# A change to a kernel

A Trainium2 kernel in raw Bass. Each change is traced through the code before it is run; then its result is given, and at the end why.

## The inputs

From the reference program:

~~~python
D_MODEL = 1024
BATCH = 1
SEQ = 1024
DEPTH = 1
MLA_HEADS = 8
QK_NOPE = 64
QK_ROPE = 32
V_HEAD = 64
Q_LORA = 256
KV_LORA = 128
ROPE_THETA = 10000.0
Q_BLOCK = 128
MLA_WIDTH = MLA_HEADS * V_HEAD
RWKV_HEADS = 8
RWKV_HEAD = 64
RWKV_WIDTH = RWKV_HEADS * RWKV_HEAD
DECAY_LORA = 64
A_LORA = 64
GATE_LORA = 128
GN_EPS = 64e-5
N_BRANCHES = 2
MIX_WIDTH = MLA_WIDTH + RWKV_WIDTH
FFN_HIDDEN = 2816
CONV_WIDTH = 3
NORM_EPS = 1e-6
MLA_COLS = Q_LORA + KV_LORA + QK_ROPE
RWKV_COLS = 3 * RWKV_WIDTH + A_LORA + 2 * DECAY_LORA + 2 * GATE_LORA
GATE_COLS = N_BRANCHES * D_MODEL
IN_COLS = MLA_COLS + RWKV_COLS + GATE_COLS
N_MIXERS = 4
D_FF = 4 * D_MODEL
RMS_EPS = 1e-6
CONV_KERNEL = 31
SHORT_CONV = 3
FOX_HEADS = 16
FOX_HEAD_DIM = D_MODEL // FOX_HEADS
GLA_HEADS = 4
GLA_DK = D_MODEL // 2
GLA_DV = D_MODEL
GLA_DK_HEAD = GLA_DK // GLA_HEADS
GLA_DV_HEAD = GLA_DV // GLA_HEADS
GLA_GATE_RANK = 16
GLA_TAU = 16.0
GLA_CHUNK = 64
_drawn_inputs = setup_inputs
def setup_inputs(seed=0):
    out = dict(first_inputs(seed))
    for name, value in second_inputs(seed + 1).items():
        if name != "x":
            out[name + "_2"] = value
    return out
def setup_inputs(seed=0):
    import zlib
    import numpy as np
    out = dict(_drawn_inputs(seed))
    spreads = {}
    factors = {'b_gate': 3.178,
     'q_a_norm_g': 8.0,
     'kv_a_norm_g': 8.0,
     'qn_norm_g': 8.0,
     'qr_norm_g': 8.0,
     'kn_norm_g': 8.0,
     'kr_norm_g': 8.0,
     'w2': 64.0,
     'a0': 14.144,
     'ln_x_b': 30.069,
     'ffn_conv_b': 19.98,
     'a_b_in_2': 67.212,
     'a_conv_b_2': 59.531,
     'a_ln_b_2': 86.914,
     'a_b_out_2': 60.801,
     'a2': 3.703,
     'k_k': 24.317,
     'k_a': 8.0,
     'r_k': 4.833,
     'ln_x_g': 8.0,
     'norm_ffn_g': 5.502,
     'mix_norm_2': 26.4,
     'mlp_norm_2': 3.738,
     'a_ln_g_2': 32.294}
    for name, (base, spread) in spreads.items():
        noise = np.random.default_rng([zlib.crc32(name.encode()), seed]).standard_normal(out[name].shape)
        drawn = base * np.exp(spread * noise) if base else spread * noise
        out[name] = __import__('jax').numpy.asarray(drawn.astype(out[name].dtype))
    for name, factor in factors.items():
        out[name] = (out[name] * factor).astype(out[name].dtype)
    return out
~~~

## The kernel

This version passes the check below. Parts that the changes do not touch are left out, as marked.

~~~python
import math
import numpy as np
import concourse.bass as bass
from concourse import mybir
F32 = mybir.dt.float32
F32R = mybir.dt.float32r
I32 = mybir.dt.int32
OP = mybir.AluOpType
AF = mybir.ActivationFunctionType
AX = mybir.AxisListType.X
S = 1024
KB = 1024
KAPPA = math.exp(-0.5)
VC = {}
def _vcols():
    at = 0
# ... lines 17 to 25 left out
CC = {}
def _ccols():
    at = 0
# ... lines 29 to 37 left out
    same = (t[:, None] // 64) == (t[None, :] // 64)
    c[:, CC["ident"]:CC["ident"] + 128] = np.eye(128)
    c[:, CC["ones"]:CC["ones"] + 128] = 1.0
    c[:, CC["id64"]:CC["id64"] + 64] = np.tile(np.eye(64), (2, 1))
# ... lines 42 to 75 left out
TILES = (0, 7, 1, 6, 2, 5, 3, 4)
ATT = 0.49
# ... lines 78 to 80 left out
    def up(self, *key):
        self.n += 1
        if self.fixed:
            assert self.value[key] == self.n, (self.sem.name, key)
        else:
            assert key not in self.value, (self.sem.name, key)
            self.value[key] = self.n
        return self.sem, 1
    def by(self, *key):
        return self.sem, self.value[key] if self.fixed else 1
# ... lines 91 to 94 left out
class Landings:
    def __init__(self, nc, name, n):
        self.sems, self.value, self.k, self.fixed = [nc.alloc_semaphore(f"{name}{i}") for i in range(n)], {}, 0, False
    def up(self, *key):
        i, self.k = self.k, self.k + 1
        at = (self.sems[i % len(self.sems)], 16 * (i // len(self.sems) + 1))
        if self.fixed:
            assert self.value[key][1] == at[1], key
        else:
            assert key not in self.value, key
            self.value[key] = at
        return at[0], 16
    def before(self):
        return [(self.sems[self.k % len(self.sems)], 16 * (self.k // len(self.sems)))] if self.k >= len(self.sems) else []
    def by(self, *key):
        return self.value[key] if self.fixed else (self.sems[0], 16)
# ... lines 111 to 119 left out
        self.aps, self.free, self.k, self.at = aps, [[] for _ in aps], 0, {}
    def take(self, key, *empties):
        i, self.k = self.k % len(self.aps), self.k + 1
        before, self.free[i], self.at[key] = self.free[i], list(empties), i
        return self.aps[i], [sig.by(*k) for sig, *k in before]
    def bank(self, *key):
        return self.aps[self.at.get(key, 0)]
# ... lines 127 to 129 left out
    def then_inc(self, sem, n):
        pass
    def wait_ge(self, sem, n):
        pass
# ... lines 134 to 137 left out
def build(nc, A, out):
    base = -(-nc.sbuf_base // 64) * 64
    def sb(name, kb, shape, dt=F32):
        return nc.alloc_sbuf_tensor_at(name, shape, dt, offset=base + int(kb * 1024))
# ... lines 142 to 155 left out
    ps = nc.alloc_psum_tensor("ps", [128, 4096], F32)
    bank = [ps[:, 512 * i:512 * (i + 1)] for i in range(8)]
# ... lines 158 to 167 left out
    def K(name, n, o=0):
        return cc[:, CC[name] + o:CC[name] + o + n]
    def vec(name, i=0, p0=0, p1=128):
        return vc[p0:p1, VC[name] + i:VC[name] + i + 1]
    ident, ones = K("ident", 128), K("ones", 128)
# ... lines 173 to 579 left out
        for m, src in enumerate((QN, KN)):
# ... lines 581 to 740 left out
    NF = 10
    rwf = dram("rwf", [8, 128, NF * 512])
# ... lines 743 to 745 left out
    t_pre, v_pre, a_pre, g_pre, d_f = signals("t_pre"), signals("v_pre"), signals("a_pre"), signals("g_pre"), landings("d_f", 8)
    LO = (("a", 0, 128, 0, 0), ("yf", 0, 128, 0, 4), ("yb", 0, 64, 1, 1), ("gf", 0, 128, 2, 2), ("gb", 0, 128, 3, 3))
    def row(name):
# ... lines 749 to 756 left out
    def pre_pe(e):
        empty = {"r": (a_pre, "r"), "k": (v_pre, "k"), "v": (a_pre, "v"), "a": (v_pre, "a0"), "yf": (v_pre, "w0f"),
# ... lines 759 to 827 left out
    def pre_pool(e):
        for n in range(8):
# ... lines 830 to 838 left out
            e.tensor_tensor(w[:, 5, :], w[:, 4, :], row("r_k"), OP.mult).then_inc(*g_pre.up(n, "rkr"))
            e.wait_ge(*v_pre.by(n, "bonus"))
            e.tensor_tensor(f[:, 5, :], w[:, 6, :], row("ln_b"), OP.add).then_inc(*g_pre.up(n, "bonus"))
            e.wait_ge(*g_pre.by(n, "bonus"))
            e.wait_ge(*a_pre.by(n, "wb"))
            e.dma_start(rwf[TILES[n]], f[:, :, :].rearrange("p f c -> p (f c)")).then_inc(*d_f.up(n))
# ... lines 845 to 849 left out
    L2 = [[sb(f"L2{d}{i}", ((164, 170), (148, 176))[d][i], [128, 3, 512]) for i in range(2)] for d in range(2)]
    wring = banks(bank[0:4])
    t_w, v_w, a_w, g_w = ([signals(f"{x}_w{d}") for d in range(2)] for x in "tvag")
    d_l, d_n, d_ob = ([landings(f"{x}{d}", n) for d in range(2)] for x, n in (("d_l", 4), ("d_n", 9), ("d_ob", 1)))
    d_lng = landings("d_lng", 1)
    v_ini = signals("v_ini")
    class Way:
        def __init__(x, d, kb, kx, ky, kz):
            x.sghi = sb(f"sghi{d}", kb + 0, [128, 512], F32R)
            x.sglo = sb(f"sglo{d}", kb + 2, [128, 512], F32R)
# ... lines 860 to 895 stand in the diff
            return ap.rearrange("p (g s b) -> p g s b", s=2, b=b_)[:, :, s, :]
        return ap.rearrange("p h (g s b) -> p h g s b", s=2, b=b_)[:, :, :, s, :]
    def packed(ap, lev):
        return ap[:, 0:256].rearrange("p (h g b) -> p h g b", h=8, b=1 << lev)
    def wfields(d, s):
# ... lines 901 to 917 stand in the diff
            e.wait_ge(*t_w[d].by(s - 1, "D"))
# ... lines 919 to 933 stand in the diff
            b1 = wtake(e, d, s, "cum1", (a, s, "E3"))
            b2 = wtake(e, d, s, "D", (a, s, "eD"))
            for n, ap in enumerate((b0, b1)):
                e.matmul(ap, trir[:, 2 * d + n, :], x.sghi[:, :], start=True, stop=False)
                m = e.matmul(ap, trir[:, 2 * d + n, :], x.sglo[:, :], start=False, stop=True)
            m.then_inc(*t.up(s, "cum"))
# ... lines 940 to 997 stand in the diff
                ap = wtake(e, d, s, "X4", (v, s, "X", 4))
                for i in range(8):
                    for cc_ in range(2):
                        m = e.matmul(ap[cols(cc_), 32 * i:32 * (i + 1)], x.XT[cols(cc_), i, :],
                                     part(Y[cols(cc_), i, :], lev, d), start=True, stop=True)
                m.then_inc(*t.up(s, "X4"))
            ap = wtake(e, d, s, ("XT", lev), (v, s, "XT", lev))
            for i in range(8):
                for cc_ in range(2):
# ... lines 1007 to 1133 stand in the diff
            if s:
                e.wait_ge(*d_n[d].by(s - 1, "st"))
# ... lines 1136 to 1156 stand in the diff
            e.wait_ge(*t.by(s, "Y", lev))
# ... lines 1158 to 1165 stand in the diff
                e.tensor_tensor(Xs, packed(wring.bank(d, s, "X4"), lev), Xs, OP.add).then_inc(*v.up(s, "X", 4))
# ... lines 1167 to 1237 stand in the diff
            e.tensor_tensor(x.Os[:, :], x.Os[:, :], lng[:, :], OP.mult).then_inc(*g.up(s, "Oln"))
            e.wait_ge(*g.by(s, "Oln"))
            e.wait_ge(*d_l[d].by(s, "v"))
            e.wait_ge(*d_l[d].by(s, "g"))
            e.tensor_tensor(x.Os[:, :], x.Os[:, :], bon, OP.add).then_inc(*g.up(s, "Ob"))
            e.wait_ge(*g.by(s, "Ob"))
            e.tensor_tensor(x.Os[:, :], x.Os[:, :], gd, OP.mult).then_inc(*g.up(s, "Og"))
            e.wait_ge(*g.by(s, "Og"))
# ... lines 1246 to 1254 stand in the diff
            e.wait_ge(*d_n[d].by(s, "st"))
            e.wait_ge(*t_w[d].by(s, "SC", 1))
# ... lines 1257 to 1262 stand in the diff
    Vh = [sb(f"Vh{i}", 32 + 2 * i, [128, 8, 64]) for i in range(2)]
    Oh = [sb(f"Oh{i}", 36 + 2 * i, [64, 512]) for i in range(2)]
    st_m = sb("st_m", 40, [128, 64])
# ... lines 1266 to 1274 left out
    def vh_sp(e, h):
        if h >= 2:
            e.wait_ge(*t_at.by("O", 8 * h - 9))
# ... lines 1278 to 1330 left out
    def att_act(e, u, c):
# ... lines 1332 to 1345 left out
        elif u and u % 2 == 0:
# ... lines 1347 to 1349 left out
            e.wait_ge(*t_at.by("O", w))
            if k >= 2 and g % 2 == 0:
                e.wait_ge(*d_oa.by(k - 2))
            e.activation(Oh[k % 2][:, 256 * (g % 2):256 * (g % 2) + 256], bank[7][0:64, 0:256], AF.Copy).then_inc(*a_at.up("O", w))
    def att_pool(e, u, c):
        if c == 1 and u and u % 4 == 0:
# ... lines 1356 to 1358 left out
            e.wait_ge(*a_at.by("O", w))
            e.dma_start(oas[h // 2, 64 * (h % 2):64 * (h % 2) + 64, 512 * (g // 2):512 * (g // 2) + 512],
                        Oh[k % 2][:, :]).then_inc(*d_oa.up(k))
    def att_sp(e, u, c):
        if c == 0 and u < 64 and u >= 8:
            h, j = u // 8, u % 8
            if j == 1 and h < 7:
# ... lines 1366 to 1393 stand in the diff
        e.wait_ge(*a_pre.all())
        e.wait_ge(*g_pre.all())
    def stored(e):
        for w in d_f.all():
            e.wait_ge(*w)
    def scan_pe(e):
        e.wait_ge(*v_pre.all())
        e.wait_ge(*a_pre.all())
        e.wait_ge(*v_ini.by("S", 1))
        scan(e, w_pe, att_pe)
    def scan_dve(e):
# ... lines 1405 to 1411 stand in the diff
        stored(e)
        scan(e, w_act, att_act)
    def scan_pool(e):
        pre_over(e)
        stored(e)
        scan(e, w_pool, att_pool)
    def scan_sp(e):
# ... lines 1419 to 1426 stand in the diff
            qk_sp(e, h)
            vh_sp(e, h)
        scan(e, w_sp, att_sp)
    def scan_over(e):
        for d in range(2):
            e.wait_ge(*t_w[d].all())
            e.wait_ge(*v_w[d].all())
            e.wait_ge(*a_w[d].all())
            e.wait_ge(*g_w[d].all())
            for w in d_ob[d].all():
# ... lines 1437 to 1534 left out
    def mix_pe(e):
# ... lines 1536 to 1546 left out
        for n in range(8):
# ... lines 1548 to 1550 left out
            W, c0_, c1_ = weights(p, 8), 128 * (n % 2), 128 * (n % 2) + 128
# ... lines 1552 to 1569 left out
        for (p, n0), key, empty in zip(names, tiles, empties):
# ... lines 1571 to 1605 left out
    def down_pe(e, p, t, v, b):
        panel_pe(e, p)
        W = weights(p, 2)
# ... lines 1609 to 1620 left out
    def ffn_pe(e):
        for blk in range(11):
            for k in range(2):
# ... lines 1624 to 1626 left out
                W = weights(p, 8)
# ... lines 1628 to 1698 left out
    Y = sb("Yc", 152, [128, 8, S])
# ... lines 1700 to 1705 left out
    NV_ = 31 - NPE
# ... lines 1707 to 1717 left out
    def conv_pe(e):
        for ch in range(8):
            p = PIX[f"ci{ch}"]
            panel_pe(e, p)
            W = weights(p, 8)
# ... lines 1723 to 1779 left out
    def conv_act(e):
        e.wait_ge(*v_h.by(2, "lo", 7))
        n = 0
        for ch in range(8):
# ... lines 1784 to 1787 left out
            if ch == 7:
                for k in range(NPE):
                    if k >= 2:
                        e.wait_ge(*t_cv.by("taps", 7, k - 2))
                    e.activation(dl[k % 2][:, :], ident, AF.Copy,
                                 scale=vec("a_conv_w", 31 * 7 + NV_ + k)).then_inc(*a_cv.up("dg", 7, k))
# ... lines 1794 to 1798 left out
            for q in range(1, NV_):
# ... lines 1800 to 1802 left out
                e.activation(pp[q % 2][:, :], u[:, CUT + q:S + q], AF.Copy,
                             scale=vec("a_conv_w", 31 * ch + q)).then_inc(*a_cv.up("tap", ch, q))
            panels_after(panel_act, e, PIX[f"ci{ch}"])
            if ch < 7:
                for k in range(NPE):
                    if ch:
                        e.wait_ge(*t_cv.by("taps", ch - 1, k))
                    e.activation(dg[k][:, :], ident, AF.Copy,
                                 scale=vec("a_conv_w", 31 * ch + NV_ + k)).then_inc(*a_cv.up("dg", ch, k))
# ... lines 1812 to 1843 left out
                e.tensor_tensor(Y[:, ch, :], Y[:, ch, :], mrs, OP.subtract).then_inc(*v_ln.up("Y", ch))
# ... lines 1845 to 1848 left out
            e.tensor_scalar(mrs[:, hs(h)], ring.bank("var", h), 1.0 / KB, 1e-6, OP.mult, OP.add).then_inc(*v_ln.up("var", h))
# ... lines 1850 to 1862 left out
            e.tensor_tensor(Y[:, ch, :], Y[:, ch, :], mrs, OP.subtract).then_inc(*g_ln.up("Y", ch))
# ... lines 1864 to 2089 left out
    def cols(name, i, v):
        V[:v.shape[0], VC[name] + i] = v
# ... lines 2092 to 2129 left out
    R = wi[:, 416:2400]
# ... lines 2131 to 2183 left out
~~~

## The check

Each version is built for the chip and then run in the instruction-level simulator with its race detector on. The run must end, and the outputs must be finite and agree with the reference within bounds. A version can fail by a data race, a semaphore race, a deadlock, NaN or inf, wrong values, a read of memory that it has not written, or a refusal by the build. The simulator fills memory that was never written with NaN and refuses most reads of bytes that still belong to an earlier tile.

## Change 1, to the kernel above

~~~diff
--- before.py
+++ after.py
@@ -860,36 +860,41 @@
             x.BT = sb(f"BT{d}", kb + 4, [128, 4, 128])
             x.KT = sb(f"KT{d}", kb + 6, [128, 4, 128])
             x.Dn = sb(f"Dn{d}", kb + 0, [128, 2048])
+            x.X = sb(f"X{d}", kb + 0, [128, 8, 64])
+            x.Y = sb(f"Y{d}", kb + 2, [128, 8, 64])
             x.E1 = sb(f"E1{d}", kb + 8, [128, 512])
             x.E2 = sb(f"E2{d}", kb + 10, [128, 512])
+            x.WU = sb(f"WU{d}", kb + 8, [128, 8, 2, 64])
             x.E3 = sb(f"E3{d}", kb + 12, [128, 512])
-            x.At = sb(f"At{d}", kb + 14, [128, 512])
-            x.Rt = sb(f"Rt{d}", kb + 16, [128, 512])
-            x.Bt = sb(f"Bt{d}", kb + 18, [128, 512])
-            x.Kt = sb(f"Kt{d}", kb + 20, [128, 512])
-            x.AR = sb(f"AR{d}", kb + 22, [128, 4, 2, 128])
-            x.SC = sb(f"SC{d}", kb + 26, [128, 8, 4, 64])
-            x.X = sb(f"X{d}", kx, [128, 8, 64])
-            x.XT = sb(f"XT{d}", kx + 2, [128, 8, 64])
-            x.Y = sb(f"Y{d}", kx + 4, [128, 8, 64])
-            x.WT = sb(f"WT{d}", kx + 6, [128, 2, 4, 64])
-            x.DMm = sb(f"DMm{d}", ky, [128, 2, 4, 128])
-            x.Sb = sb(f"Sb{d}", ky + 4, [128, 4, 128])
-            x.Os = sb(f"Os{d}", ky + 6, [128, 512])
+            x.SC = sb(f"SC{d}", kb + 14, [128, 4, 5, 2, 64])
+            x.AP = sb(f"AP{d}", kb + 24, [128, 4, 2, 128])
+            x.AR = sb(f"AR{d}", kb + 28, [128, 4, 2, 192])
+            x.Rt = sb(f"Rt{d}", kx, [128, 512])
+            x.Kt = sb(f"Kt{d}", kx + 2, [128, 512])
+            x.RG = sb(f"RG{d}", kx + 4, [128, 2, 4, 128])
+            x.XT = sb(f"XT{d}", ky, [128, 8, 64])
+            x.H = sb(f"H{d}", ky + 2, [128, 2, 4, 64])
+            x.Os = sb(f"Os{d}", ky + 4, [128, 512])
+            x.St = [sb(f"St{d}{i}", ky + 6 + i, [128, 4, 64]) for i in range(2)]
             x.sc = sb(f"sc{d}", kz, [128, 64])
             x.Nc = sb(f"Nc{d}", kz + 0.25, [128, 8, 16])
             x.Xc = sb(f"Xc{d}", kz + 0.75, [128, 8, 16])
             x.pr = sb(f"pr{d}", kz + 1.25, [128, 8, 16])
-            x.PVs = x.E2[:, :].rearrange("p (h c) -> p h c", h=8)
             x.Y2 = x.E3[:, :].rearrange("p (h c) -> p h c", h=8)
-            x.Us = x.E3
+            x.At = x.AP[:, :, 0, :]
+            x.Bt = x.SC[:, :, 4, :, :].rearrange("t p h c -> t p (h c)")
     D = [Way(0, 42, 76, 84, 92), Way(1, 93.75, 154, 186, 162)]
-    HH = [(e, p) for e in range(2) for p in range(4)]
-    NP_ = 16
+    HH = [(h, p) for p in range(4) for h in range(2)]
+    KA, KR, BA, BR = range(4)
+    ROWS_OF = {"row0": range(1, 6), "row1": range(6, 10), "row2": range(10, 13), "row3": range(13, 16)}
     def tile_of(d, s):
         return s if d == 0 else 7 - s
     def cols(n):
         return slice(64 * n, 64 * (n + 1))
+    def head(h, p):
+        return slice(128 * p + 64 * h, 128 * p + 64 * h + 64)
+    def pairs(x):
+        return x.rearrange("t (p c) -> t p c", p=4)
     def part(ap, lev, s):
         b_ = 1 << lev
         if len(ap.shape) == 2:
@@ -901,17 +906,9 @@
         r_, k_, kk, b_, sg = (L1[d][:, i, :] for i in range(5))
         v_, bon, gd = (L2[d][s % 2][:, i, :] for i in range(3))
         return r_, k_, kk, b_, sg, v_, bon, gd
-    def load_sp(e, d, s):
-        if s >= 8:
-            return
+    def load1_sp(e, d, s):
         j = tile_of(d, s)
-        if s >= 2:
-            e.wait_ge(*g_w[d].by(s - 2, "Og"))
-            e.wait_ge(*t_w[d].by(s - 2, "O", 1))
         e.wait_ge(*d_f.by(TILES.index(j)))
-        o = L2[d][s % 2]
-        e.dma_start(o[:, 0:2, :].rearrange("p f c -> p (f c)"), rwf[j][:, 4 * 512:6 * 512]).then_inc(*d_l[d].up(s, "v"))
-        e.dma_start(o[:, 2, :], rwf[j][:, (7 + 2 * d) * 512:(8 + 2 * d) * 512]).then_inc(*d_l[d].up(s, "g"))
         if s:
             e.wait_ge(*v_w[d].by(s - 1, "Bt"))
             e.wait_ge(*g_w[d].by(s - 1, "Kt"))
@@ -919,15 +916,24 @@
         o = L1[d]
         e.dma_start(o[:, 0:4, :].rearrange("p f c -> p (f c)"), rwf[j][:, 0:4 * 512]).then_inc(*d_l[d].up(s, "r"))
         e.dma_start(o[:, 4, :], rwf[j][:, (6 + 2 * d) * 512:(7 + 2 * d) * 512]).then_inc(*d_l[d].up(s, "sg"))
+    def load2_sp(e, d, s):
+        j = tile_of(d, s)
+        e.wait_ge(*d_f.by(TILES.index(j)))
+        if s >= 2:
+            e.wait_ge(*g_w[d].by(s - 2, "Og"))
+            e.wait_ge(*t_w[d].by(s - 2, "H"))
+        o = L2[d][s % 2]
+        e.dma_start(o[:, 0:2, :].rearrange("p f c -> p (f c)"), rwf[j][:, 4 * 512:6 * 512]).then_inc(*d_l[d].up(s, "v"))
+        e.dma_start(o[:, 2, :], rwf[j][:, (7 + 2 * d) * 512:(8 + 2 * d) * 512]).then_inc(*d_l[d].up(s, "g"))
     def wtake(e, d, s, name, *empties):
         ap, waits = wring.take((d, s, name), *empties)
         for w in waits:
             e.wait_ge(*w)
         return ap
     def w_pe(e, d, s, c):
-        x, t, v, a = D[d], t_w[d], v_w[d], a_w[d]
+        x, t, v, a, g = D[d], t_w[d], v_w[d], a_w[d], g_w[d]
         r_, k_, kk, b_, sg, v_, bon, gd = wfields(d, s)
-        if c == 1:
+        if c == "cum":
             e.wait_ge(*v.by(s, "sglo"))
             e.wait_ge(*d_l[d].by(s, "r"))
             b0 = wtake(e, d, s, "cum0", (a, s, "E2"))
@@ -940,58 +946,60 @@
             for p in range(4):
                 m = e.matmul(b2[:, 2 * p:2 * p + 2], sg[:, 128 * p:128 * (p + 1)], K("ones2", 2), start=True, stop=True)
             m.then_inc(*t.up(s, "D"))
-        if c == 2:
-            for n, (name, src, sig) in enumerate((("At", x.At, v), ("Bt", x.Bt, v), ("Rt", x.Rt, g_w[d]), ("Kt", x.Kt, g_w[d]))):
-                ap = wtake(e, d, s, name, (a, s, name + "T") if n % 2 == 0 else (v, s, name + "T"))
+        if c == "turn":
+            for name, sig, empty in (("At", v, a), ("Bt", v, v), ("Rt", g, a), ("Kt", g, v)):
+                ap = wtake(e, d, s, name, (empty, s, name + "T"))
                 e.wait_ge(*sig.by(s, name))
                 for p in range(4):
-                    m = e.transpose(ap[:, 128 * p:128 * (p + 1)], src[:, 128 * p:128 * (p + 1)], ident)
+                    src = {"At": x.AP[:, p, 0, :], "Bt": x.SC[:, p, 4, :, :].rearrange("t h c -> t (h c)"), "Rt": x.Rt[:, 128 * p:128 * (p + 1)],
+                           "Kt": x.Kt[:, 128 * p:128 * (p + 1)]}[name]
+                    m = e.transpose(ap[:, 128 * p:128 * (p + 1)], src, ident)
                 m.then_inc(*t.up(s, name))
-        if c == 3:
+        if c == "scores":
             e.wait_ge(*a.by(s, "RtT"))
             e.wait_ge(*v.by(s, "KtT"))
             for half in range(2):
-                bb = [wtake(e, d, s, ("SC", half, q), (v, s, "SC", half, q)) for q in range(2)]
-                for cc_ in range(2):
-                    for q in range(2):
-                        p = 2 * half + q
-                        for w, y in ((x.BT, 0), (x.KT, 128)):
+                bb = [wtake(e, d, s, ("SC", half, h), (v, s, "SC", half, h)) for h in range(2)]
+                for q in range(2):
+                    p = 2 * half + q
+                    for w, y in ((x.KT, 0), (x.BT, 128)):
+                        for cc_ in range(2):
                             for h in range(2):
                                 m = e.matmul(bb[h][cols(cc_), 256 * q + y:256 * q + y + 128], w[cols(h), p, cols(cc_)],
-                                             x.AR[cols(h), p, cc_, :], start=True, stop=True)
+                                             x.AR[cols(h), p, cc_, 0:128], start=True, stop=True)
                 m.then_inc(*t.up(s, "SC", half))
-        if c == 4:
+        if c == "PV":
             e.wait_ge(*v.by(s, "SC", 1, 1))
             ap = wtake(e, d, s, "PV", (a, s, "PV"))
             e.wait_ge(*d_l[d].by(s, "v"))
             e.wait_ge(*d_l[d].by(s, "g"))
-            for cc_ in range(2):
-                for i, (h, p) in enumerate(HH):
-                    m = e.matmul(ap[cols(cc_), 64 * i:64 * (i + 1)], x.SC[cols(cc_), i, 2, :],
-                                 v_[cols(cc_), 128 * p + 64 * h:128 * p + 64 * h + 64], start=True, stop=True)
+            for i, (h, p) in enumerate(HH):
+                for cc_ in range(2):
+                    m = e.matmul(ap[cols(cc_), 64 * i:64 * (i + 1)], x.SC[cols(cc_), p, KA, h, :], v_[cols(cc_), head(h, p)],
+                                 start=True, stop=True)
             m.then_inc(*t.up(s, "PV"))
-        if c == 7:
-            e.wait_ge(*g_w[d].by(s, "XT"))
+        if c == "X":
+            e.wait_ge(*g.by(s, "XT"))
             ap = wtake(e, d, s, "X", (a, s, "X"))
             for i in range(8):
                 for cc_ in range(2):
                     m = e.matmul(ap[cols(cc_), 64 * i:64 * (i + 1)], x.XT[cols(cc_), i, :], K("id64", 64)[cols(cc_), :],
                                  start=True, stop=True)
             m.then_inc(*t.up(s, "X"))
-        if c in (8, 10):
-            lev = 4 if c == 8 else 5
-            if c == 8:
+        if c in ("Y4", "Y5"):
+            lev = int(c[1])
+            if lev == 4:
                 e.wait_ge(*a.by(s, "X"))
             else:
                 e.wait_ge(*v.by(s, "XT", 4))
             ap = wtake(e, d, s, ("Y", lev), (v, s, "Y", lev))
-            for i in range(8):
+            for i, (h, p) in enumerate(HH):
                 for cc_ in range(2):
-                    m = e.matmul(ap[cols(cc_), 32 * i:32 * (i + 1)], x.SC[cols(cc_), i, 0, :],
+                    m = e.matmul(ap[cols(cc_), 32 * i:32 * (i + 1)], x.SC[cols(cc_), p, BA, h, :],
                                  part(x.X[cols(cc_), i, :], lev, d), start=True, stop=True)
             m.then_inc(*t.up(s, "Y", lev))
-        if c in (9, 11):
-            lev = 4 if c == 9 else 5
+        if c in ("X4", "X5"):
+            lev = int(c[1])
             Y = (x.Y, x.Y2)[lev % 2]
             e.wait_ge(*v.by(s, "Y", lev))
             if lev < 5:
@@ -1007,127 +1015,153 @@
                     m = e.matmul(ap[cols(cc_), 32 * i:32 * (i + 1)], Y[cols(cc_), i, :],
                                  part(x.XT[cols(cc_), i, :], lev, 1 - d), start=True, stop=True)
             m.then_inc(*t.up(s, "XT", lev))
-        if c == 12:
+        if c == "WU":
             e.wait_ge(*v.by(s, "XT", 5))
-            bb = [wtake(e, d, s, ("W", n), (a, s, "W", n)) for n in range(2)]
+            e.wait_ge(*a.by(s, "PV"))
+            bb = [wtake(e, d, s, ("WU", n), ((a, v)[n], s, "WU", n)) for n in range(2)]
+            for n in range(2):
+                for i in range(4):
+                    for cc_ in range(2):
+                        m = e.matmul(bb[n][cols(cc_), 128 * i:128 * (i + 1)], x.XT[cols(cc_), 4 * n + i, :],
+                                     x.AP[cols(cc_), 2 * n + i // 2, :, cols(i % 2)], start=True, stop=True)
+                m.then_inc(*t.up(s, "WU", n))
+        if c == "RG":
+            e.wait_ge(*a.by(s, "WU", 0))
+            e.wait_ge(*v.by(s, "WU", 1))
+            bb = [wtake(e, d, s, ("RG", n), (v, s, "RG", n)) for n in range(2)]
+            for p in range(4):
+                for h in range(2):
+                    for cc_ in range(2):
+                        m = e.matmul(bb[cc_][cols(h), 128 * p:128 * (p + 1)], x.WU[cols(cc_), 2 * p + h, 0, :],
+                                     x.SC[cols(cc_), p, BR:BR + 2, h, :], start=True, stop=True)
+            m.then_inc(*t.up(s, "RG"))
+        if c == "OH":
+            Ob = wtake(e, d, s, "Oi", (a, s, "Oi"))
+            Hb = wtake(e, d, s, "H", (a, s, "H"))
             for i, (h, p) in enumerate(HH):
                 for cc_ in range(2):
-                    m = e.matmul(bb[cc_][cols(h), 64 * p:64 * (p + 1)], x.At[cols(cc_), 128 * p + 64 * h:128 * p + 64 * h + 64],
-                                 x.XT[cols(cc_), i, :], start=True, stop=True)
-            m.then_inc(*t.up(s, "W"))
-        if c in (13, 14):
-            n = c - 13
+                    e.matmul(Ob[cols(cc_), head(h, p)], x.SC[cols(cc_), p, KR, h, :], v_[cols(cc_), head(h, p)],
+                             start=i == 0, stop=False, skip_group_check=True)
+            for p in range(4):
+                for cc_ in range(2):
+                    for h in range(2):
+                        e.matmul(Hb[cols(h), 256 * cc_ + 64 * p:256 * cc_ + 64 * (p + 1)], x.Kt[cols(cc_), head(h, p)],
+                                 v_[cols(cc_), head(h, p)], start=p == 0 and cc_ == 0, stop=False, skip_group_check=True)
+            for i, (h, p) in enumerate(HH):
+                for cc_ in range(2):
+                    m = e.matmul(Ob[cols(cc_), head(h, p)], x.SC[cols(cc_), p, BR, h, :], x.WU[cols(cc_), i, 1, :],
+                                 start=False, stop=i == 7, skip_group_check=True)
+            m.then_inc(*t.up(s, "Oi"))
+            for p in range(4):
+                for cc_ in range(2):
+                    for h in range(2):
+                        m = e.matmul(Hb[cols(h), 256 * cc_ + 64 * p:256 * cc_ + 64 * (p + 1)], x.SC[cols(cc_), p, 4, h, :],
+                                     x.WU[cols(cc_), 2 * p + h, 1, :], start=False, stop=p == 3 and cc_ == 1,
+                                     skip_group_check=True)
+            m.then_inc(*t.up(s, "H"))
+        if c in ("S0", "S1"):
+            n = int(c[1])
             cc_ = n if d == 0 else 1 - n
-            q = cols(cc_)
             if n == 0:
-                e.wait_ge(*a.by(s, "PV"))
-                e.wait_ge(*a.by(s, "W", 1))
-            ap = wtake(e, d, s, ("U", n), (v, s, "U", n))
-            for i, (h, p) in enumerate(HH):
-                e.matmul(ap[q, 128 * p + 64 * h:128 * p + 64 * h + 64], x.XT[q, i, :], x.PVs[q, i, :], start=i == 0,
-                         stop=False, skip_group_check=True)
+                e.wait_ge(*v.by(s, "RG", 1))
             if s or n:
-                e.wait_ge(*(v.by(s, "S", n - 1) if n else v.by(s - 1, "S", 1)))
+                e.wait_ge(*(v.by(s, "S", 0) if n else v.by(s - 1, "S", 1)))
             else:
                 e.wait_ge(*v_ini.by("S", d))
-            for p in range(4):
-                m = e.matmul(ap[q, 128 * p:128 * (p + 1)], x.WT[:, cc_, p, :], x.Sb[:, p, :], start=False, stop=p == 3,
-                             skip_group_check=True)
-            m.then_inc(*t.up(s, "U", n))
-            Ob = wtake(e, d, s, ("O", n), (a, s, "O", n))
-            for p in range(4):
-                m = e.matmul(Ob[q, 128 * p:128 * (p + 1)], x.AR[:, p, cc_, 64:128], x.Sb[:, p, :], start=p == 0, stop=False,
-                             skip_group_check=True)
-            m.then_inc(*t.up(s, "R", n))
-            for i, (h, p) in enumerate(HH):
-                f = slice(128 * p + 64 * h, 128 * p + 64 * h + 64)
-                e.matmul(Ob[q, f], x.SC[q, i, 3, :], v_[q, f], start=False, stop=False, skip_group_check=True)
             ap = wtake(e, d, s, ("S", n), (v, s, "S+", n))
             for p in range(4):
-                f = slice(128 * p, 128 * (p + 1))
-                e.matmul(ap[:, f], x.Kt[q, f], v_[q, f], start=p == 0, stop=False, skip_group_check=True)
-            e.wait_ge(*v.by(s, "U", n))
+                for h in range(2):
+                    m = e.matmul(ap[cols(h), 64 * p:64 * (p + 1)], x.RG[cols(h), cc_, p, 64:128], x.St[n][cols(h), p, :],
+                                 start=True, stop=True)
+            m.then_inc(*t.up(s, "S", n))
+            ap = wtake(e, d, s, ("O", n), (v, s, "O", n))
             for p in range(4):
-                f = slice(128 * p, 128 * (p + 1))
-                m = e.matmul(ap[:, f], x.Bt[q, f], x.Us[q, f], start=False, stop=p == 3, skip_group_check=True)
-            m.then_inc(*t.up(s, "S", n))
-            for i, (h, p) in enumerate(HH):
-                f = slice(128 * p + 64 * h, 128 * p + 64 * h + 64)
-                m = e.matmul(Ob[q, f], x.SC[q, i, 1, :], x.Us[q, f], start=False, stop=i == 7, skip_group_check=True)
+                for h in range(2):
+                    m = e.matmul(ap[cols(cc_), head(h, p)], x.RG[cols(h), cc_, p, 0:64], x.St[n][cols(h), p, :],
+                                 start=True, stop=True)
             m.then_inc(*t.up(s, "O", n))
     def w_act(e, d, s, c):
         x, t, a = D[d], t_w[d], a_w[d]
         r_, k_, kk, b_, sg, v_, bon, gd = wfields(d, s)
-        if c == 0:
+        if c == "split":
             e.wait_ge(*d_l[d].by(s, "r"))
             e.wait_ge(*d_l[d].by(s, "sg"))
             if s:
-                e.wait_ge(*v_w[d].by(s - 1, "row", 15))
+                e.wait_ge(*t.by(s - 1, "Y", 5))
             e.activation(x.sghi[:, :], sg, AF.Copy).then_inc(*a.up(s, "sghi"))
-        if c == 1:
+        if c == "cum":
             e.wait_ge(*t.by(s, "cum"))
             if s:
-                e.wait_ge(*v_w[d].by(s - 1, "var"))
-                e.wait_ge(*g_w[d].by(s - 1, "DM", 1))
-                e.wait_ge(*t.by(s - 1, "O", 1))
+                e.wait_ge(*t.by(s - 1, "H"))
             e.activation(x.E1[:, :], wring.bank(d, s, "cum0"), AF.Exp, scale=-KAPPA).then_inc(*a.up(s, "E1"))
             e.activation(x.E2[:, :], wring.bank(d, s, "cum0"), AF.Exp, scale=KAPPA).then_inc(*a.up(s, "E2"))
             e.activation(x.E3[:, :], wring.bank(d, s, "cum1"), AF.Exp, scale=-KAPPA).then_inc(*a.up(s, "E3"))
             e.wait_ge(*t.by(s, "D"))
-            e.activation(x.sc[:, 0:8], wring.bank(d, s, "D")[:, 0:8], AF.Exp, scale=-KAPPA).then_inc(*a.up(s, "eD"))
-        if c == 2:
+            if s >= 2:
+                e.wait_ge(*v_w[d].by(s - 2, "S", 1))
+            e.activation(x.sc[:, 8 * (s % 2):8 * (s % 2) + 8], wring.bank(d, s, "D")[:, 0:8], AF.Exp,
+                         scale=-KAPPA).then_inc(*a.up(s, "eD"))
+        if c == "turn":
             for n, name in ((0, "At"), (1, "Rt")):
                 e.wait_ge(*t.by(s, name))
-                if s and n == 0:
-                    e.wait_ge(*t.by(s - 1, "O", 1))
+                if s and n == 1:
+                    e.wait_ge(*v_w[d].by(s - 1, "RG", 1))
                 e.activation(x.AR[:, :, :, 64 * n:64 * n + 64],
                              wring.bank(d, s, name).rearrange("q (p c t) -> q p c t", p=4, c=2),
                              AF.Copy).then_inc(*a.up(s, name + "T"))
-        if c == 4:
+        if c == "PV":
             e.wait_ge(*t.by(s, "PV"))
-            e.wait_ge(*g_w[d].by(s, "Kt"))
-            e.activation(x.PVs[:, :, :].rearrange("p h c -> p (h c)"), wring.bank(d, s, "PV"), AF.Copy).then_inc(*a.up(s, "PV"))
-        if c == 7:
+            e.activation(x.AP[:, :, 1, :], pairs(wring.bank(d, s, "PV")),
+                         AF.Copy).then_inc(*a.up(s, "PV"))
+        if c == "X":
             e.wait_ge(*t.by(s, "X"))
             e.activation(x.X[:, :, :].rearrange("p h t -> p (h t)"), wring.bank(d, s, "X"), AF.Copy).then_inc(*a.up(s, "X"))
-        if c == 12:
-            e.wait_ge(*t.by(s, "W"))
-            for n in range(2):
-                e.activation(x.WT[:, n, :, :].rearrange("q p t -> q (p t)"), wring.bank(d, s, ("W", n))[:, 0:256],
-                             AF.Copy).then_inc(*a.up(s, "W", n))
-        if c in (13, 14):
-            n = c - 13
-            q = cols(n if d == 0 else 1 - n)
-            e.wait_ge(*t.by(s, "O", n))
-            if s and n == 0:
+        if c == "WU":
+            e.wait_ge(*t.by(s, "WU", 0))
+            e.wait_ge(*(v_w[d].by(s - 1, "sum2") if s else v_w[d].by(s, "Nc0")))
+            e.activation(x.WU[:, 0:4, :, :].rearrange("p h m c -> p (h m c)"), wring.bank(d, s, ("WU", 0)),
+                         AF.Copy).then_inc(*a.up(s, "WU", 0))
+        if c == "OH":
+            e.wait_ge(*t.by(s, "Oi"))
+            if s:
                 e.wait_ge(*d_ob[d].by(s - 1))
-            e.activation(x.Os[q, :], wring.bank(d, s, ("O", n))[q, :], AF.Copy).then_inc(*a.up(s, "O", n))
-        if c == 15:
+            e.activation(x.Os[:, :], wring.bank(d, s, "Oi"), AF.Copy).then_inc(*a.up(s, "Oi"))
+            e.wait_ge(*t.by(s, "H"))
+            if s:
+                e.wait_ge(*v_w[d].by(s - 1, "S+", 1))
+            e.activation(x.H[:, :, :, :].rearrange("p n q c -> p (n q c)"), wring.bank(d, s, "H"), AF.Copy).then_inc(*a.up(s, "H"))
+        if c == "post1":
             e.wait_ge(*v_w[d].by(s, "O-mu"))
+            e.wait_ge(*(v_w[d].by(s + 1, "Nc0") if s < 7 else t.by(s, "H")))
             e.activation(x.E1[:, :], x.Os[:, :], AF.Square).then_inc(*a.up(s, "O2"))
     def w_dve(e, d, s, c):
         x, t, v, a, g = D[d], t_w[d], v_w[d], a_w[d], g_w[d]
         r_, k_, kk, b_, sg, v_, bon, gd = wfields(d, s)
         sc = x.sc
-        if c == 0:
+        if c == "split":
             e.wait_ge(*a.by(s, "sghi"))
             e.tensor_tensor(x.sglo[:, :], sg, x.sghi[:, :].bitcast(F32), OP.subtract).then_inc(*v.up(s, "sglo"))
-        if c == 2:
+        if c == "mul":
             e.wait_ge(*a.by(s, "E3"))
-            e.scalar_tensor_tensor(out=x.At[:, :], in0=kk, scalar=-1.0, in1=x.E3[:, :], op0=OP.mult,
+            e.scalar_tensor_tensor(out=x.At, in0=pairs(kk), scalar=-1.0, in1=pairs(x.E3[:, :]), op0=OP.mult,
                                    op1=OP.mult).then_inc(*v.up(s, "At"))
-            e.tensor_tensor(x.Bt[:, :], b_, x.E2[:, :], OP.mult).then_inc(*v.up(s, "Bt"))
+            if s:
+                e.wait_ge(*t.by(s - 1, "H"))
+            e.tensor_tensor(x.Bt, pairs(b_), pairs(x.E2[:, :]), OP.mult).then_inc(*v.up(s, "Bt"))
+        if c == "turn":
             for name, dst in (("Bt", x.BT), ("Kt", x.KT)):
                 e.wait_ge(*t.by(s, name))
                 e.tensor_copy(dst[:, :, :].rearrange("q p t -> q (p t)"), wring.bank(d, s, name)).then_inc(*v.up(s, name + "T"))
-        if c == 3:
+        if c == "scores":
             for half in range(2):
                 e.wait_ge(*t.by(s, "SC", half))
                 for h in range(2):
-                    e.tensor_tensor(x.SC[:, 4 * h + 2 * half:4 * h + 2 * half + 2, :, :].rearrange("p h m t -> p h (m t)"),
-                                    wring.bank(d, s, ("SC", half, h)).rearrange("p (h m) -> p h m", h=2),
-                                    K("smask", 256, 256 * d)[:, None, :].broadcast_to([128, 2, 256]),
+                    e.tensor_tensor(x.SC[:, 2 * half:2 * half + 2, 0:4, h, :],
+                                    wring.bank(d, s, ("SC", half, h)).rearrange("p (q m t) -> p q m t", q=2, m=4),
+                                    K("smask", 256, 256 * d).rearrange("p (m t) -> p m t", m=4)[:, None, :, :]
+                                    .broadcast_to([128, 2, 4, 64]),
                                     OP.mult).then_inc(*v.up(s, "SC", half, h))
+        if c == "Nc":
             e1v = x.E1[:, :].rearrange("p (h t) -> p h t", h=8)
             id16 = K("id16", 16)[:, None, :].broadcast_to([128, 8, 16])
             e.wait_ge(*g.by(s, "bm"))
@@ -1136,21 +1170,23 @@
             e.tensor_reduce(x.Nc[:, :, :], e1v.rearrange("p h (b t) -> p h t b", b=4), AX, OP.add).then_inc(*v.up(s, "Nc0"))
             e.wait_ge(*v.by(s, "Nc0"))
             e.tensor_tensor(x.Nc[:, :, :], x.Nc[:, :, :], id16, OP.add).then_inc(*v.up(s, "Nc"))
+            if s:
+                e.wait_ge(*g.by(s - 1, "XT"))
             e.tensor_copy(x.Xc[:, :, :], id16).then_inc(*v.up(s, "Xc"))
-        if c in (5, 6):
+        if c in ROWS_OF:
             Dv = x.Dn[:, :].rearrange("p (u h t) -> p h u t", u=16, h=8)
-            if c == 5:
+            if c == "row0":
                 for q in range(8):
                     e.wait_ge(*d_n[d].by(s, q))
                 e.wait_ge(*v.by(s, "Xc"))
-            for n in range(1, 9) if c == 5 else range(9, 16):
+            for n in ROWS_OF[c]:
                 y, u = (n, slice(0, n + 1)) if d == 0 else (15 - n, slice(15 - n, 16))
                 e.tensor_tensor(x.pr[:, :, 0:n + 1], x.Xc[:, :, u], Dv[:, :, u, y], OP.mult).then_inc(*v.up(s, "prod", n))
                 e.wait_ge(*v.by(s, "prod", n))
                 e.tensor_reduce(x.Xc[:, :, y:y + 1], x.pr[:, :, 0:n + 1], AX, OP.add).then_inc(*v.up(s, "row", n))
                 e.wait_ge(*v.by(s, "row", n))
-        if c in (8, 10):
-            lev = 4 if c == 8 else 5
+        if c in ("Y4", "Y5"):
+            lev = int(c[1])
             Y = (x.Y, x.Y2)[lev % 2]
             m = part(K("lmask", 64, 64 * (2 * d + lev - 4)), lev, d)
             m = m[:, None, :, :].broadcast_to([128, 8, 32 >> lev, 1 << lev])
@@ -1158,8 +1194,8 @@
             e.wait_ge(*g.by(s, "Y0", lev))
             e.tensor_tensor(part(Y[:, :, :], lev, d), packed(wring.bank(d, s, ("Y", lev)), lev), m,
                             OP.mult).then_inc(*v.up(s, "Y", lev))
-        if c in (9, 11):
-            lev = 4 if c == 9 else 5
+        if c in ("X4", "X5"):
+            lev = int(c[1])
             if lev < 5:
                 Xs = part(x.X[:, :, :], lev, d)
                 e.wait_ge(*t.by(s, "X4"))
@@ -1167,71 +1203,72 @@
             Xs = part(x.XT[:, :, :], lev, 1 - d)
             e.wait_ge(*t.by(s, "XT", lev))
             e.tensor_tensor(Xs, packed(wring.bank(d, s, ("XT", lev)), lev), Xs, OP.add).then_inc(*v.up(s, "XT", lev))
-        if c in (13, 14):
-            n = c - 13
+        if c == "WU":
+            e.wait_ge(*t.by(s, "WU", 1))
+            e.wait_ge(*g.by(s, "Kt"))
+            e.tensor_copy(x.WU[:, 4:8, :, :].rearrange("p h m c -> p (h m c)"),
+                          wring.bank(d, s, ("WU", 1))).then_inc(*v.up(s, "WU", 1))
+        if c == "RG":
+            e.wait_ge(*t.by(s, "RG"))
+            for n in range(2):
+                e.tensor_tensor(x.RG[:, n, :, :], wring.bank(d, s, ("RG", n)).rearrange("q (p t) -> q p t", p=4),
+                                x.AR[:, :, n, 64:192], OP.add).then_inc(*v.up(s, "RG", n))
+        if c in ("S0", "S1"):
+            n = int(c[1])
             cc_ = n if d == 0 else 1 - n
             q = cols(cc_)
-            e.wait_ge(*t.by(s, "U", n))
-            e.tensor_copy(x.Us[q, :], wring.bank(d, s, ("U", n))[q, :]).then_inc(*v.up(s, "U", n))
+            dm = sc[:, 8 * (s % 2):8 * (s % 2) + 8].rearrange("p (q c) -> p q c", q=4)[:, :, cc_:cc_ + 1]
             e.wait_ge(*t.by(s, "S", n))
-            e.tensor_tensor(x.Sb[:, :, :], wring.bank(d, s, ("S", n)).rearrange("q (p c) -> q p c", p=4), x.Sb[:, :, :],
-                            OP.add).then_inc(*v.up(s, "S+", n))
+            e.wait_ge(*a.by(s, "H"))
+            e.tensor_tensor(x.St[1 - n][:, :, :], wring.bank(d, s, ("S", n))[:, 0:256].rearrange("q (p c) -> q p c", p=4),
+                            x.H[:, cc_, :, :], OP.add).then_inc(*v.up(s, "S+", n))
             e.wait_ge(*v.by(s, "S+", n))
-            if n == 0:
-                e.wait_ge(*g.by(s, "DM", 1))
-            e.tensor_tensor(x.Sb[:, :, :], x.Sb[:, :, :], x.DMm[:, cc_, :, :], OP.mult).then_inc(*v.up(s, "S", n))
-        if c == 15:
-            e.wait_ge(*a.by(s, "O", 1))
+            e.tensor_tensor(x.St[1 - n][:, :, :], x.St[1 - n][:, :, :], dm.broadcast_to([128, 4, 64]),
+                            OP.mult).then_inc(*v.up(s, "S", n))
+            e.wait_ge(*t.by(s, "O", n))
+            e.tensor_tensor(x.Os[q, :], wring.bank(d, s, ("O", n))[q, :], x.Os[q, :], OP.add).then_inc(*v.up(s, "O", n))
+        if c == "post1":
+            e.wait_ge(*v.by(s, "O", 1))
             e.tensor_reduce(sc[:, 16:24], heads(x.Os[:, :]), AX, OP.add).then_inc(*v.up(s, "sum"))
             e.wait_ge(*v.by(s, "sum"))
             e.tensor_scalar(sc[:, 16:24], sc[:, 16:24], 1.0 / 64, None, OP.mult).then_inc(*v.up(s, "mu"))
             e.wait_ge(*v.by(s, "mu"))
             e.tensor_tensor(heads(x.Os[:, :]), heads(x.Os[:, :]), over(sc[:, 16:24]), OP.subtract).then_inc(*v.up(s, "O-mu"))
+        if c == "post2":
             e.wait_ge(*a.by(s, "O2"))
             e.tensor_reduce(sc[:, 24:32], heads(x.E1[:, :]), AX, OP.add).then_inc(*v.up(s, "sum2"))
             e.wait_ge(*v.by(s, "sum2"))
             e.tensor_scalar(sc[:, 24:32], sc[:, 24:32], 1.0 / 64, 64e-5, OP.mult, OP.add).then_inc(*v.up(s, "var"))
-        if c == 16:
+        if c == "post3":
             e.wait_ge(*g.by(s, "rstd"))
             e.tensor_tensor(heads(x.Os[:, :]), heads(x.Os[:, :]), over(sc[:, 32:40]), OP.mult).then_inc(*v.up(s, "On"))
     def w_pool(e, d, s, c):
         x, t, v, a, g = D[d], t_w[d], v_w[d], a_w[d], g_w[d]
         r_, k_, kk, b_, sg, v_, bon, gd = wfields(d, s)
-        if c == 2:
+        if c == "mul":
             e.wait_ge(*a.by(s, "E2"))
             e.tensor_tensor(x.Rt[:, :], r_, x.E1[:, :], OP.mult).then_inc(*g.up(s, "Rt"))
             e.tensor_tensor(x.Kt[:, :], k_, x.E2[:, :], OP.mult).then_inc(*g.up(s, "Kt"))
-            e.wait_ge(*a.by(s, "eD"))
-            if s:
-                e.wait_ge(*v.by(s - 1, "S", 1))
-            dm = x.sc[:, 0:8].rearrange("p (q c) -> p q c", q=4)
-            for n in range(2):
-                e.tensor_tensor(x.DMm[:, n, :, :], K("bd", 128)[:, None, :].broadcast_to([128, 4, 128]),
-                                dm[:, :, n:n + 1].broadcast_to([128, 4, 128]), OP.mult).then_inc(*g.up(s, "DM", n))
-        if c == 3:
+        if c == "PV":
             e.wait_ge(*v.by(s, "SC", 1, 1))
             e.wait_ge(*g.by(s, "Rt"))
-            e.tensor_tensor(x.E1[:, :].rearrange("p (h t) -> p h t", h=8), x.SC[:, :, 0, :],
-                            K("bm", 64)[:, None, :].broadcast_to([128, 8, 64]), OP.mult).then_inc(*g.up(s, "bm"))
-        if c == 6:
+            e.tensor_tensor(x.E1[:, :].rearrange("t (p h c) -> t p h c", p=4, h=2), x.SC[:, :, BA, :, :],
+                            K("bm", 64)[:, None, None, :].broadcast_to([128, 4, 2, 64]), OP.mult).then_inc(*g.up(s, "bm"))
+        if c == "spread":
             e.wait_ge(*v.by(s, "row", 15))
             if s:
-                e.wait_ge(*t.by(s - 1, "O", 1))
+                e.wait_ge(*t.by(s - 1, "WU", 1))
             e.tensor_tensor(x.XT[:, :, :].rearrange("p h (b t) -> p h b t", b=4),
                             x.Xc[:, :, None, :].broadcast_to([128, 8, 4, 16]),
                             K("bm", 64).rearrange("p (b t) -> p b t", b=4)[:, None, :, :].broadcast_to([128, 8, 4, 16]),
                             OP.mult).then_inc(*g.up(s, "XT"))
-        if c in (8, 10):
-            lev = 4 if c == 8 else 5
-            if lev == 4 and s:
-                e.wait_ge(*t.by(s - 1, "XT", 4))
-            if lev == 5:
-                e.wait_ge(*v.by(s, "At"))
-            e.memset((x.Y, x.Y2)[lev % 2][:, :, :], 0.0).then_inc(*g.up(s, "Y0", lev))
-        if c == 15:
+            e.memset(x.Y[:, :, :], 0.0).then_inc(*g.up(s, "Y0", 4))
+            e.wait_ge(*v.by(s, "At"))
+            e.memset(x.Y2[:, :, :], 0.0).then_inc(*g.up(s, "Y0", 5))
+        if c == "post2":
             e.wait_ge(*v.by(s, "var"))
             e.tensor_tensor(x.sc[:, 32:40], x.sc[:, 24:32], K("mhalf", 8), OP.pow).then_inc(*g.up(s, "rstd"))
-        if c == 16:
+        if c == "post3":
             e.wait_ge(*v.by(s, "On"))
             if s == 0:
                 e.wait_ge(*d_lng.by())
@@ -1246,9 +1283,9 @@
             e.dma_start(obs[d, tile_of(d, s)], x.Os[:, :]).then_inc(*d_ob[d].up(s))
     def w_sp(e, d, s, c):
         x = D[d]
-        if c == 2:
-            load_sp(e, d, s + 1)
-        if c == 3:
+        if c == "turn" and s < 7:
+            load1_sp(e, d, s + 1)
+        if c == "Nc":
             nb = nbs[d, s % 2]
             e.wait_ge(*v_w[d].by(s, "Nc"))
             e.dma_start(nb, x.Nc[:, :, :].rearrange("p h t -> p (h t)")).then_inc(*d_n[d].up(s, "st"))
@@ -1257,6 +1294,8 @@
             for q in range(8):
                 e.dma_start(x.Dn[16 * q:16 * (q + 1), :], nb[16 * q:16 * (q + 1), :].rearrange("u f -> (u f)")[None, :]
                             .broadcast_to([16, 2048])).then_inc(*d_n[d].up(s, q))
+        if c == "row3" and s < 7:
+            load2_sp(e, d, s + 1)
     qk = [sb(f"qk{i}", 8 * i, [96, 2, S]) for i in range(2)]
     Pb = [sb(f"Pb{i}", 16 + 4 * i, [128, S]) for i in range(2)]
     PT = sb("PT", 24, [128, 8, 256])
@@ -1366,28 +1405,37 @@
                 qk_sp(e, h + 1)
             if j == 3 and h < 7:
                 vh_sp(e, h + 1)
+    BEFORE = ("split", "cum", "mul", "turn", "scores", "PV", "Nc")
+    BETWEEN = ("S0", "S1", "post1", "row0", "post2", "row1", "post3", "row2", "row3")
+    AFTER = ("spread", "X", "Y4", "X4", "Y5", "X5", "WU", "RG", "OH")
+    LATER, UNITS = 12, 130
+    def way_calls():
+        made = []
+        for s in range(9):
+            for c in BEFORE + BETWEEN + AFTER:
+                late = c in ("S0", "S1", "post1", "post2", "post3")
+                if late and s:
+                    made.append((s - 1, c))
+                if not late and s < 8:
+                    made.append((s, c))
+        return made
     def slots():
-        made, credit, at = [], 0.0, 0
-        for call in range(8 * NP_ + 1):
+        calls = way_calls()
+        n, made, at = len(calls) + LATER, [], 0
+        for k in range(n):
             for d in range(2):
-                made.append((d, call))
-                credit += ATT
-                while credit >= 1:
-                    credit -= 1
-                    made.append((2, at))
-                    at += 1
-        return made + [(2, i) for i in range(at, 130)]
+                if 0 <= k - LATER * d < len(calls):
+                    made.append((d, *calls[k - LATER * d]))
+            while at < UNITS * (k + 1) // n:
+                made.append((2, at // 2, at % 2))
+                at += 1
+        return made
     def scan(e, w_, a_):
-        for who, call in slots():
+        for who, s, c in slots():
             if who == 2:
-                if call < 130:
-                    a_(e, call // 2, call % 2)
+                a_(e, s, c)
             else:
-                s, c = divmod(call, NP_)
-                if c == 0 and s:
-                    w_(e, who, s - 1, NP_)
-                if s < 8:
-                    w_(e, who, s, c)
+                w_(e, who, s, c)
     def pre_over(e):
         e.wait_ge(*t_pre.all())
         e.wait_ge(*v_pre.all())
@@ -1405,7 +1453,8 @@
         pre_over(e)
         stored(e)
         for d in range(2):
-            e.memset(D[d].Sb[:, :, :], 0.0).then_inc(*v_ini.up("S", d))
+            e.tensor_copy(D[d].AR[:, :, :, 128:192], K("id64", 64)[:, None, None, :].broadcast_to([128, 4, 2, 64]))
+            e.memset(D[d].St[0][:, :, :], 0.0).then_inc(*v_ini.up("S", d))
         scan(e, w_dve, att_dve)
     def scan_act(e):
         pre_over(e)
@@ -1419,8 +1468,9 @@
         e.wait_ge(*g_pre.all())
         e.wait_ge(*t_pre.all())
         e.dma_start(lng[:, :], A["rows"][6:7, :].broadcast_to([128, 512])).then_inc(*d_lng.up())
-        load_sp(e, 0, 0)
-        load_sp(e, 1, 0)
+        for d in range(2):
+            load2_sp(e, d, 0)
+            load1_sp(e, d, 0)
         pre_over(e)
         stored(e)
         for h in range(2):
~~~

### Trace

1. Hunks in order.
   - Way: new SBUF map. X, Y alias Dn; WU aliases E1/E2; SC gets a fifth slot for Bt; AP holds At and PV; AR widens to 192; RG, H and two St are new; HH is pair-major.
   - Loads: split into load1_sp and load2_sp, over the `d_l` semaphores.
   - PE: turn, scores, PV, WU, RG, OH, S0/S1, over ring banks 0-3.
   - ACT, DVE, Pool: matching evacuations and waits.
   - SP: load2 moves to row3.
   - Scheduler: way_calls and slots, way 1 twelve calls later.
   - scan_dve: identity copied into AR, St[0] zeroed.

2. Space. SC is 4·5·2·64·4 = 10 KiB at kb+14..24, AP 4 KiB to 28, AR 6 KiB to 34. For way 0, 42+34 = 76 = kx. Rt, Kt and RG reach 84; XT, H, Os and St reach 92; sc, Nc, Xc and pr end at 93.75. Way 1 ends at 127.75, with 154..162, 162..163.75 and 186..194. L2 uses 148..154, 164..176 and 176..182. No two of these ranges overlap.

3. Are score slots permuted correctly? PE writes KT at y=0 and BT at y=128, each against At then Rt, giving m = KA, KR, BA, BR = 0..3. DVE stores m into `x.SC[:, 2*half:..., 0:4, h, :]`. The mask's construction is left out; its position pattern must serve A,R,A,R, and both halves need the same causal pair. Pool's bm reads BA into `(p h c)`, which is i = 2p+h, as HH now orders. PV column 64i equals 128p+64h, so `pairs` fits AP.

4. Does the algebra hold? WU is XT^T[At, PV]. RG is W^T[BR, Bt] plus AR[64:192] = [Rt^T, I]. S is G^T St + H, then decay; O is RG[0:64]^T St + Oi. H = Kt^T v + Bt^T U. This matches the removed recurrence. St: S0 reads St[0] and writes St[1], S1 the reverse, so the next step reads St[0], which starts at zero.

5. Are the accumulation bits sound? Ob has `start=i == 0` once per cc_, on separate quadrants. Hb has start at p=0, cc_=0 for each h. Other first writes meet clear bits and overwrite; the second passes add. By the Trainium skill's "PSUM — Partial Sum Buffer", disjoint columns behind one first_mm are sound. S and O use start=True per slice with no later accumulation, and only bits clear. Hb columns reach 256+192+64 = 512, one bank.

6. WU over E1/E2. The ACT half writes E1 after `sum2` of s-1, which follows O2, itself after Nc0(s). At s=0 it waits Nc0. The DVE half covers E2 and waits `Kt`; DVE's own Bt read came earlier and was transposed by PE. The next E1/E2/E3 writes wait `t.by(s - 1, "H")`, the last WU read. Closed.

7. X, Y over Dn. Pool waits row 15 before Y; ACT's X follows XT through t X. sghi(s) waits Y5(s-1), the last PE read of X, and PE issued it after v XT4, so Y's readers are done too. sglo follows sghi. The Dn DMAs wait SC,1, after sghi, sglo, BT and KT were read.

8. Other reuse.
   - SC[4]: Bt(s) waits H(s-1).
   - AP: DVE waited WU,1(s-1) and ACT waited H(s-1).
   - AR Rt part: waits v RG,1(s-1); At part: H(s-1).
   - RG: DVE saw t O,1(s-1) in S1.
   - H: ACT waits S+,1(s-1). Os: `d_ob[d].by(s - 1)`.
   - XT: Pool waits WU,1(s-1). Xc: DVE waits g XT(s-1).
   - sc halves: eD waits S,1(s-2).
   - St[1]: written after t S,0(s), issued behind O,1(s-1); St[0] likewise behind O,0.

   The identity copy in AR has no increment, but the following memset on DVE has one, and DVE is strict FIFO. PE waits v_ini, and DVE later waits PE results that depend on it.

9. Load semaphores, four per way. v0→0, g0→1, r0→2, sg0→3, then r1→0 at 32, sg1→1, v1→2, g1→3. Can r1 raise semaphore 0 before v0 landed, since PV waits v0 only after turn? Nothing printed makes SP wait for v0. The skill's DMA page warns about two in-flight DMAs sharing a semaphore. The removed load_sp issued v1 on semaphore 0 behind v0 with only a `d_f` wait at s=1, so the hazard's form is not new and that version passes; some risk remains. Both DMAs leave the SP queue in order.

10. L2 reuse: load2(s+1) waits Og(s-1) and H(s-1). post3(s-1) precedes row3(s) in the list, so no cycle. L1 reuse waits Bt, Kt and D of s.

11. Deadlock. Each engine walks the same slots. For s=0: seven BEFORE, row0..row3, AFTER. Middle trip s=4: Nc(4) precedes post1(3), so `Nc0` of s+1 is reachable. s=8 has only late calls for 7, where ACT waits H(7). WU waits sum2(s-1), earlier in BETWEEN. Ring takes: turn uses four banks and scores wraps after them, with each evacuation in the same or an earlier call. S0 on DVE waits a H, from an earlier call. Attention emits at = 0..129, as before.

12. Row tiles. In S0, `ap[cols(cc_), head(h, p)]` is written from rows cols(0) and cols(1): one bank, same quadrants, two row tiles. Hb is the same with cc_. The PSUM page says two TensorE writes from different row tiles into one bank × quadrant can collide on hardware. The removed W used one bank per cc_. No printed line separates these. Whether the simulator models concurrent row tiles is not shown; they are same-engine accesses in program order to disjoint columns, so this is a possible fault, not a certain one.

13. Operands: PSUM inputs are one per DVE op, Pool touches SBUF only, free dims stay at three, and both SBUF inputs start in one quadrant.

14. Weighing: the row-tile sharing in O and H is the riskiest new access, with the shared `d_l` semaphores behind it. For the data hazards, the riskiest new alias is WU over E1, closed by the `sum2` wait and `t.by(s - 1, "H")`. Nothing fails on every schedule in program-order terms. The forecast is a pass, with a data race through PSUM as the main alternative.

Verdict before the run: it passes the check (chance of passing: 69 in 100).

### Result

The version failed with a data race.

~~~text
PsumBankConflict: PSUM bank conflict (core 0): PE WRITE(ps) and the earlier PE WRITE(ps) both use PSUM bank 3, partitions 0-31, and nothing orders them: the earlier instruction is PE instruction #2725 and engine PE is only synchronized with PE instructions through #2686. PSUM collision: two Tensor Engine matmuls from different row tiles (stationary operands at SBUF partitions 0 and 64, tiling mode 64x64) write the same PSUM bank quadrant (partitions 0-63 and 0-63) without ordering. The PE array runs different row tiles of one tiling mode concurrently; on trn2 this is NRT error 1004 (PSUM_COLLISION) at 4 or more fp32 columns per matmul and silently wrong sums at 1-2 columns.
Prior Instruction I-3357 :  PE Matmult out=[dt.float32@ps_set+1536:[[4096, 64], [1, 64]]] in=[dt.float32@L200_109_set:[[1536, 64], [1, 64]], dt.float32@Kt0_128_set:[[512, 64], [1, 64]]] start_tensor_calc=True stop_tensor_calc=False tile_size=(64, 64) tile_position=(0, 0) 
Current Instruction I-3359 :  PE Matmult out=[dt.float32@ps_set+1792:[[4096, 64], [1, 64]]] in=[dt.float32@L200_109_set+98304:[[1536, 64], [1, 64]], dt.float32@Kt0_128_set+32768:[[512, 64], [1, 64]]] start_tensor_calc=False stop_tensor_calc=False tile_size=(64, 64) tile_position=(64, 0) 
  F
~~~

## Trying a fix

Step 12 found it: `Hb` takes `Kt` rows 0 (I-3357) and 64 (I-3359) into partitions 0-63 of bank 3, unordered row tiles. `O` has the same slip over `h`. A bank per row tile, as RG has, keeps both packings.

~~~diff
--- before.py
+++ after.py
@@ -1038,5 +1038,5 @@
         if c == "OH":
             Ob = wtake(e, d, s, "Oi", (a, s, "Oi"))
-            Hb = wtake(e, d, s, "H", (a, s, "H"))
+            Hb = [wtake(e, d, s, ("H", n), (a, s, "H", n)) for n in range(2)]
             for i, (h, p) in enumerate(HH):
                 for cc_ in range(2):
@@ -1046,6 +1046,6 @@
                 for cc_ in range(2):
                     for h in range(2):
-                        e.matmul(Hb[cols(h), 256 * cc_ + 64 * p:256 * cc_ + 64 * (p + 1)], x.Kt[cols(cc_), head(h, p)],
-                                 v_[cols(cc_), head(h, p)], start=p == 0 and cc_ == 0, stop=False, skip_group_check=True)
+                        e.matmul(Hb[cc_][cols(h), 64 * p:64 * (p + 1)], x.Kt[cols(cc_), head(h, p)],
+                                 v_[cols(cc_), head(h, p)], start=p == 0, stop=False, skip_group_check=True)
             for i, (h, p) in enumerate(HH):
                 for cc_ in range(2):
@@ -1056,6 +1056,6 @@
                 for cc_ in range(2):
                     for h in range(2):
-                        m = e.matmul(Hb[cols(h), 256 * cc_ + 64 * p:256 * cc_ + 64 * (p + 1)], x.SC[cols(cc_), p, 4, h, :],
-                                     x.WU[cols(cc_), 2 * p + h, 1, :], start=False, stop=p == 3 and cc_ == 1,
+                        m = e.matmul(Hb[cc_][cols(h), 64 * p:64 * (p + 1)], x.SC[cols(cc_), p, 4, h, :],
+                                     x.WU[cols(cc_), 2 * p + h, 1, :], start=False, stop=p == 3,
                                      skip_group_check=True)
             m.then_inc(*t.up(s, "H"))
@@ -1075,8 +1075,8 @@
                                  start=True, stop=True)
             m.then_inc(*t.up(s, "S", n))
-            ap = wtake(e, d, s, ("O", n), (v, s, "O", n))
+            bb = [wtake(e, d, s, ("O", n, h), (v, s, "O", n, h)) for h in range(2)]
             for p in range(4):
                 for h in range(2):
-                    m = e.matmul(ap[cols(cc_), head(h, p)], x.RG[cols(h), cc_, p, 0:64], x.St[n][cols(h), p, :],
+                    m = e.matmul(bb[h][cols(cc_), 64 * p:64 * (p + 1)], x.RG[cols(h), cc_, p, 0:64], x.St[n][cols(h), p, :],
                                  start=True, stop=True)
             m.then_inc(*t.up(s, "O", n))
@@ -1130,5 +1130,7 @@
             if s:
                 e.wait_ge(*v_w[d].by(s - 1, "S+", 1))
-            e.activation(x.H[:, :, :, :].rearrange("p n q c -> p (n q c)"), wring.bank(d, s, "H"), AF.Copy).then_inc(*a.up(s, "H"))
+            for n in range(2):
+                e.activation(x.H[:, n, :, :].rearrange("p q c -> p (q c)"), wring.bank(d, s, ("H", n))[:, 0:256],
+                             AF.Copy).then_inc(*a.up(s, "H", n))
         if c == "post1":
             e.wait_ge(*v_w[d].by(s, "O-mu"))
@@ -1220,5 +1222,5 @@
             dm = sc[:, 8 * (s % 2):8 * (s % 2) + 8].rearrange("p (q c) -> p q c", q=4)[:, :, cc_:cc_ + 1]
             e.wait_ge(*t.by(s, "S", n))
-            e.wait_ge(*a.by(s, "H"))
+            e.wait_ge(*a.by(s, "H", 1))
             e.tensor_tensor(x.St[1 - n][:, :, :], wring.bank(d, s, ("S", n))[:, 0:256].rearrange("q (p c) -> q p c", p=4),
                             x.H[:, cc_, :, :], OP.add).then_inc(*v.up(s, "S+", n))
@@ -1227,7 +1229,9 @@
                             OP.mult).then_inc(*v.up(s, "S", n))
             e.wait_ge(*t.by(s, "O", n))
-            e.tensor_tensor(x.Os[q, :], wring.bank(d, s, ("O", n))[q, :], x.Os[q, :], OP.add).then_inc(*v.up(s, "O", n))
+            for h in range(2):
+                Ov = x.Os[q, :].rearrange("t (p h c) -> t p h c", p=4, h=2)[:, :, h, :]
+                e.tensor_tensor(Ov, pairs(wring.bank(d, s, ("O", n, h))[q, 0:256]), Ov, OP.add).then_inc(*v.up(s, "O", n, h))
         if c == "post1":
-            e.wait_ge(*v.by(s, "O", 1))
+            e.wait_ge(*v.by(s, "O", 1, 1))
             e.tensor_reduce(sc[:, 16:24], heads(x.Os[:, :]), AX, OP.add).then_inc(*v.up(s, "sum"))
             e.wait_ge(*v.by(s, "sum"))
~~~

Each bank of `H` and `O` now receives one row tile only, and every bank is freed by its own evacuation. `OH` and `S0`/`S1` each take three of the four ring banks, evacuated within the same call, so no deadlock over banks should follow. Each `H` bank has one start per quadrant. The remaining risks are the shared `d_l` semaphores and wrong values that the first fault hid; a pass is the likelier outcome. Chance of passing: 77 in 100.

The patched version passed the check.

The pass confirms that one bank per row tile removes the reported conflict; the patched version was not run on a chip. The patch cures the fault and gives up the single banks for `H` and `O`, with two evacuations for each. The `O` hunks were not run alone. The `d_l` sharing of step 9 is untouched; for `r1` behind `v0` an indirect wait already covers it, as the hindsight below shows.

## Why change 1 failed

The deciding rule is on the PSUM and TensorE pages and in the message: different row tiles of one tiling mode run concurrently and must not write one bank × quadrant unordered; disjoint columns do not help. Before the change, the state update took one bank per `n`, with `x.Kt[q, f]` from one cc_ only, and `W` took `bb[cc_]`. A chip would be harmed: 64 fp32 columns per matmul is in the PSUM page's error-1004 range.

The trace in hindsight. Step 12 found both sites, then discounted them: "same-engine accesses in program order to disjoint columns, so this is a possible fault, not a certain one". It assumed that queue order and separate columns protect the pair. The PSUM page it cited says software must synchronise different row tiles, and counts the whole bank × quadrant. The adjacent loop trips cc_=0 and cc_=1 have no wait between them, so the fault was there at s=0 on every schedule.

Step 5, "Are the accumulation bits sound?", cleared `Hb` on its start flags and never asked which array rows feed it. Step 14's "Nothing fails on every schedule in program-order terms" rests on those two.

The contrast was printed: `bb[cc_][cols(h), ...]` in RG and `bb[h][cols(cc_), ...]` in scores give each row tile a bank, and `Ob[cols(cc_), ...]` in `OH` gives each its own quadrants. Step 9's "Nothing printed makes SP wait for v0" missed an indirect wait. `load1_sp` waits for `Bt` of s=0 before it issues `r1`, and that `Bt` follows PE's wait for `r0`. `v0` is ahead of `r0` on the SP queue, and both are 128-partition loads over the same 16 engines. By the DMA page, each engine's completion increment lands only after that engine's earlier writes, so the count of `v0` is full before `r1` can add to its semaphore.

To carry over. When a change packs matmuls that use only part of the array's rows into fewer PSUM banks, write down for each one the row tile (the operands' start partition), the bank and the output quadrants. Compare all that no wait separates, not only neighbours: I-3357 and I-3359 have another instruction between them. Two row tiles of one tiling mode that write one bank × quadrant with nothing but queue order between them are a fault, whatever the columns.
